# A change to a kernel

A Trainium2 kernel in raw Bass. Each change is traced through the code before it is run; then its result is given, and at the end why.

## The inputs

From the reference program:

~~~python
D_MODEL = 1024
BATCH = 1
SEQ = 512
DEPTH = 2
GRID_W = 64
CTX_LEN = 256
A_WIDTH = 512
B_WIDTH = 512
A_CONV = 3
B_CONV = 31
AB_IN = 3 * A_WIDTH + 2 * B_WIDTH
AB_OUT = A_WIDTH + B_WIDTH
N_HEADS = 16
N_KV_HEADS = 4
HEAD_DIM = 64
Q_GROUP = N_HEADS // N_KV_HEADS
Q_W = N_HEADS * HEAD_DIM
KV_W = N_KV_HEADS * HEAD_DIM
WINDOW = 128
BLOCK = 128
ROPE_THETA = 10000.0
D_FF = 2816
FFN_CONV = 3
EPS = 1e-6
NEG_INF = -1e30
N_EVEN = (DEPTH + 1) // 2
N_ODD = DEPTH // 2
DEPTH_2 = 1
SSM_D_INNER = D_MODEL
SSM_HEAD_DIM = 64
SSM_HEADS = SSM_D_INNER // SSM_HEAD_DIM
SSM_GROUPS = 4
SSM_D_STATE = 128
SSM_CONV = 4
SSM_CHUNK = 128
SSM_CONV_DIM = SSM_D_INNER + 2 * SSM_GROUPS * SSM_D_STATE
SB_HEAD_DIM = 128
SB_HEADS = 4
SB_QBLK = 128
NSA_HEAD_DIM = 64
NSA_Q_HEADS = 8
NSA_KV_HEADS = 2
CMP_STRIDE = 16
CMP_LEN = 2 * CMP_STRIDE
SEL_BLOCK = 64
N_SEL = 8
WINDOW_2 = 512
NSA_QBLK = 32
D_FF_2 = 11 * D_MODEL // 4
NORM_EPS = 1e-6
NEG = -1e30
BIG = 1e30
D_IN = sum(IN_SPLIT_SIZES)
def setup_inputs(seed=0):
    out = dict(first_inputs(seed))
    for name, value in second_inputs(seed + 1).items():
        if name != "x":
            out[name + "_2"] = value
    return out
def setup_inputs(seed=0):
    import zlib
    import numpy as np
    out = dict(_drawn_inputs(seed))
    spreads = {}
    factors = {'norm_mix': 3.835,
     'norm_ffn': 4.564,
     'conv_b_bias': 31.07,
     'ln_b_gain': 64.0,
     'ln_b_bias': 64.0,
     'sinks': 64.0,
     'ssm_conv_b_2': 6.137,
     'ssm_norm_2': 4.276,
     'cmp_pos_k_2': 64.0,
     'cmp_pos_v_2': 35.92,
     'post_mix_norm_2': 3.132,
     'pre_ffn_norm_2': 3.379,
     'ffn_conv_b_2': 6.973,
     'post_ffn_norm_2': 47.838,
     'cmp_w1_k_2': 4.29,
     'cmp_w2_k_2': 4.15}
    for name, (base, spread) in spreads.items():
        noise = np.random.default_rng([zlib.crc32(name.encode()), seed]).standard_normal(out[name].shape)
        drawn = base * np.exp(spread * noise) if base else spread * noise
        out[name] = __import__('jax').numpy.asarray(drawn.astype(out[name].dtype))
    for name, factor in factors.items():
        out[name] = (out[name] * factor).astype(out[name].dtype)
    return out
~~~

## The kernel

This version passes the check below. Parts that the changes do not touch are left out, as marked.

~~~python
import numpy as np
import concourse.bass as bass
from concourse import mybir
from concourse.alu_op_type import AluOpType as ALU
ACT = mybir.ActivationFunctionType
F32 = mybir.dt.float32
F32R = mybir.dt.float32r
AX = mybir.AxisListType
P = 128
D = 1024
KD = D // P
TX, TC = 512, 256
TALL = TX + TC
SEG_BOTH = ((0, TX), (TX, TC))
# ... lines 15 to 22 left out
SLOT = 8 * P
# ... lines 24 to 26 left out
BLK = 128
# ... lines 28 to 50 left out
    at, out = 0, {}
    for name, width in table:
# ... lines 53 to 70 left out
    def wait_ge(self, sem, value):
        if self.passed.get(id(sem), 0) < value:
            self.eng.wait_ge(sem, value)
            self.passed[id(sem)] = value
class Signal:
# ... lines 76 to 81 left out
    def tick(self, *keys, bank=None, by=1):
        self.count += by
        for key in keys:
            assert self.values.get(key, self.count) == self.count, (self.name, key)
            self.values[key] = self.count
        if bank is not None:
            self.emptied[bank] = (self.name, self.count)
        return self.sem, by
# ... lines 90 to 95 left out
        self.first, self.end, self.at = 0, 8, 0
        self.held, self.place = [None] * 8, {}
# ... lines 98 to 100 left out
    def take(self, key, n=1, at=None):
        i = at
        if i is None:
            i = (self.at + n - 1) // n * n
            if i < self.first or i + n > self.end:
                i = (self.first + n - 1) // n * n
            self.at = i + n
        before = [b for b in self.held[i:i + n] if b is not None]
        self.held[i:i + n] = [key] * n
        assert key not in self.place, key
        self.place[key] = i
        return [self.empty(b) for b in dict.fromkeys(before)]
# ... lines 113 to 117 left out
def build(nc, dram, out, known):
    V, S, T, G = nc.vector, nc.scalar, nc.tensor, nc.gpsimd
# ... lines 120 to 132 left out
    NRAW, NHALF = 3, 3
# ... lines 134 to 141 left out
    def place(name, cols, dt=F32, at=None):
        where = free_at[0] if at is None else at
        assert where + 4 * cols <= top, (name, where + 4 * cols - top)
        if at is None:
            free_at[0] = (where + 4 * cols + 31) // 32 * 32
        return nc.alloc_sbuf_tensor_at(name, [P, cols], dt, offset=where)[:, :]
    def tiles(ap, width):
        return ap.rearrange("p (k t) -> p k t", t=width)
    def param(name, i=0, n=1):
        at, _ = PCOL[name]
        return params[:, at + i:at + i + n]
    def const(name):
        at, n = CCOL[name]
# ... lines 155 to 157 left out
    def heads(ap, width=SSM_P):
        return ap.rearrange("p (h w) -> p h w", w=width)
    def per_head(ap, width=SSM_P):
        return ap.unsqueeze(2).broadcast_to([P, ap.shape[1], width])
# ... lines 162 to 166 left out
    xall = tiles(place("xall", KD * TALL), TALL)
    h_at = free_at[0]
    h_hi = tiles(place("h_hi", KD * TALL, F32R), TALL)
    h_lo = tiles(place("h_lo", KD * TALL, F32R), TALL)
# ... lines 171 to 177 stand in the diff
    PAD = 15
    UW = TALL + 4 * PAD
    CW = UW - 2 * PAD
    ya_hi = tiles(place("ya_hi", 4 * TALL, F32R, at=arena), TALL)
    ya_lo = tiles(place("ya_lo", 4 * TALL, F32R, at=arena + 16 * TALL), TALL)
    upad = tiles(place("upad", 4 * UW, at=arena + 32 * TALL), UW)
    conv = tiles(place("conv", 4 * CW, at=arena + 32 * TALL + 16 * UW), CW)
    yb_hi = tiles(place("yb_hi", 4 * TALL, F32R, at=h_at), TALL)
    yb_lo = tiles(place("yb_lo", 4 * TALL, F32R, at=h_at + 16 * TALL), TALL)
# ... lines 187 to 191 left out
    for layer, width in ((0, TALL), (1, TX)):
        g_of.append((tiles(place(f"g_hi{layer}", G_TILES * width, F32R, at=arena), width),
                     tiles(place(f"g_lo{layer}", G_TILES * width, F32R, at=arena + 4 * G_TILES * width), width)))
    free_at[0] = arena
    qT = tiles(place("qT", 8 * TX), TX)
    kT = tiles(place("kT", 2 * TALL), TALL)
# ... lines 198 to 280 left out
    params_in, consts_in, x_in = signal("params_in"), signal("consts_in"), signal("x_in")
    raw_in = [signal(f"raw_in{i}") for i in range(NRAW)]
    mod_first_in = [signal(f"mod_first_in{i}") for i in range(4)]
    mod_ring_in = [signal(f"mod_ring_in{i}") for i in range(2)]
# ... lines 285 to 290 left out
    mean_made, spread, mod_turned = signal("mean_made"), signal("spread"), signal("mod_turned")
# ... lines 292 to 299 left out
    normed, tapped, gated = signal("normed"), signal("tapped"), signal("gated")
# ... lines 301 to 303 left out
    banks = Banks(known, signals)
    def ps(key, n=1):
# ... lines 306 to 311 stand in the diff
        _, kt, n = WEIGHTS[pieces[i][0]]
        return kt * n
    def ffn_order():
        done, order = 0, []
        for part, (t0, count) in enumerate(PARTS):
# ... lines 317 to 321 left out
    def part_of(t):
        return next(p for p, (t0, n) in enumerate(PARTS) if t0 <= t < t0 + n)
    def down_piece(name, base, part, m):
        return (name, base * 16 + part * 8 + m) if part < 2 else (name + "_end", base * 8 + m)
    def acts_of(what, hi, lo, n=KD):
# ... lines 327 to 378 left out
    def steps(work, n=1):
        for _ in range(n):
            next(work, None)
# ... lines 382 to 408 left out
    def tensor_program():
# ... lines 410 to 419 left out
        def take(key, n=1, at=None):
            for event in banks.take(key, n, at):
                pe.wait_ge(*event)
            return ps(key, n)
# ... lines 424 to 466 left out
        def pair_product(keys, acts, segs):
            begun = [(key, take(key, 2), *piece(*key)) for key in keys]
            for _, dst, hi, lo in begun:
                for k, (a_hi, _, made) in enumerate(acts):
                    pe.wait_ge(*hi_made[made])
                    for t0, n in segs:
                        T.matmul(dst[:, t0:t0 + n], hi[:, k, :], a_hi[:, t0:t0 + n], start=k == 0, stop=False)
                        T.matmul(dst[:, t0:t0 + n], lo[:, k, :], a_hi[:, t0:t0 + n], start=False, stop=False)
            for key, dst, hi, _ in begun:
                for k, (_, a_lo, made) in enumerate(acts):
                    pe.wait_ge(*lo_made[made])
                    for t0, n in segs:
                        ins = T.matmul(dst[:, t0:t0 + n], hi[:, k, :], a_lo[:, t0:t0 + n], start=False, stop=k == 7)
                ins.then_inc(*product_done.tick(key))
        def mean_of_squares(what, segs):
            blocks = (segs[-1][0] + segs[-1][1]) // P
            dst = take(("norm", what))
# ... lines 484 to 491 left out
                               start=True, stop=True)
# ... lines 493 to 503 stand in the diff
                    cols = slice(g // 2 * 256, (g // 2 + 1) * 256)
                    for k in range(4):
# ... lines 506 to 512 stand in the diff
                for j in range(4):
                    ins = T.matmul(dst[:, 2 * j:2 * j + 2], mod_row[:, j * P:(j + 1) * P], pick, start=True, stop=True)
                ins.then_inc(*mod_turned.tick((layer, chunk)))
                yield
        def add_gated(name, base, part, acts, segs):
            for m in range(KD):
                key = down_piece(name, base, part, m) if part is not None else (name, m)
                dst = take(key, 2)
                product(*key, acts, segs, dst)
        def ffn(name, down, base, acts, segs, what, g, work=None):
            for kind, i in ffn_order():
                if kind == "up":
                    if i == 0:
                        pair_product([(name, base * 44 + side * FFT) for side in range(2)], acts, segs)
                    for side in range(2):
                        key = (name, base * 44 + side * FFT + i)
# ... lines 529 to 535 stand in the diff
                                              for t in range(t0, t0 + n)], segs)
# ... lines 537 to 543 left out
        def apply(u):
# ... lines 545 to 547 left out
            for j, (_, n, v) in enumerate(u.keys):
# ... lines 549 to 554 left out
        pe.wait_ge(*consts_in["all"])
# ... lines 556 to 563 stand in the diff
            pe.wait_ge(*tapped["conv_b", 3])
# ... lines 565 to 569 left out
            ins.then_inc(*mean_made.tick(what))
# ... lines 571 to 585 stand in the diff
            begun.append((take(("out_ab", m), 2), *piece("out_ab", m)))
            half_product(begun[m], ya, 0, SEG_BOTH)
        for m in range(NHALF):
# ... lines 589 to 594 stand in the diff
        ffn("up", "down", 0, acts_of("ffn0", h_hi, h_lo), SEG_BOTH, "g0", g_of[0], mod_work)
        mean_of_squares("mix1", SEG_BOTH)
        pe.wait_ge(*tables_in["all"])
        h = acts_of("mix1", h_hi, h_lo)
        pair_product((("qk", 8), ("qk", 9)), h, SEG_BOTH)
# ... lines 600 to 828 left out
        for _ in scan_work:
# ... lines 830 to 833 left out
        pe.wait_ge(*dist_in["all"])
# ... lines 835 to 874 left out
        for _ in merge_work:
# ... lines 876 to 888 left out
        for kind, i in ffn_order():
# ... lines 890 to 902 left out
    def scalar_program():
        n_cast = [0]
        def casts(name, idx):
            while n_cast[0] < min(number[name, idx] + NHALF, len(pieces)):
                i = n_cast[0]
                n_cast[0] += 1
                size = piece_size(i)
                act.wait_ge(*raw_in[i % NRAW][i])
                if i >= NHALF:
                    act.wait_ge(*product_done[pieces[i - NHALF]])
                S.copy(w_hi[i % NHALF][:, 0:size], raw[i % NRAW][:, 0:size]).then_inc(*weight_hi.tick(i))
        def square(what, k, src, width):
            before = NORMS.index(what) - 1
            if k == 0:
                if before >= 0:
                    act.wait_ge(*mean_made[NORMS[before]])
                S.activation(sq_sum[:, 0:width], src, ACT.Square).then_inc(*squared.tick((what, k)))
                return
            if k > 3:
                act.wait_ge(*summed[what, k - 3])
            S.activation(scratch[k % 3][:, 0:width], src, ACT.Square).then_inc(*squared.tick((what, k)))
        def root(what, width):
            act.wait_ge(*mean_made[what])
# ... lines 926 to 932 stand in the diff
                    cols = slice(t0, t0 + n)
                    act.wait_ge(*normed[what, k, who])
                    S.activation(h_hi[:, k, cols], h_full[:, k, cols], ACT.Identity,
                                 bias=mods[layer][:, part * 8 + k, who:who + 1]
                                 ).then_inc(*hi_made.tick((what, k, who), *([(what, k)] if who + 1 == len(segs) else [])))
        def round_plain(what):
            root(what, TX)
            for k in range(KD):
# ... lines 941 to 957 stand in the diff
        def feed_forward(name, down, base, segs, what, g, conv_w, conv_b, shifts, gate_side, func, g_free,
                         after_down, work=None):
            width = segs[-1][0] + segs[-1][1]
            centre = shifts.index(0)
            bias = {}
            for kind, t in ffn_order():
                if kind == "down":
                    after_down(t)
                    continue
                for side in range(2):
                    key = (name, base * 44 + side * FFT + t)
                    tile, slot = side * FFT + t, (2 * t + side) % 5
                    casts(*key)
# ... lines 971 to 977 left out
                    S.activation(scratch[slot][:, 0:width], ps(key, 2)[:, 0:width], ACT.Identity,
# ... lines 979 to 985 stand in the diff
                act.wait_ge(*gated[what, t])
                if t < G_TILES:
                    act.wait_ge(*g_free)
# ... lines 989 to 1001 stand in the diff
            yield
# ... lines 1003 to 1020 left out
        def outcome(u, last):
            o = psum[0:HD, 7 * 512:8 * 512].rearrange("p (h q) -> p h q", q=P)
            act.wait_ge(*applied[u.tag, u.n, len(u.keys) - 1])
# ... lines 1024 to 1054 stand in the diff
            if t >= 2:
# ... lines 1056 to 1073 stand in the diff
                long_gate(t)
# ... lines 1075 to 1085 stand in the diff
            S.activation(scratch[t], scratch[t], ACT.Silu, scale=param("ln_g", t), bias=param("ln_b", t)
                         ).then_inc(*activated.tick(("yb", t)))
            act.wait_ge(*activated["yb", t])
# ... lines 1089 to 1095 stand in the diff
            if part == 2:
                act.wait_ge(*lo_made["g0", FFT - 1])
            gated_sums("down", 0, part, TALL, "mix1" if part == 2 else None)
        feed_forward("up", "down", 0, SEG_BOTH, "g0", g_of[0], "conv_ffn", None, [1, 0, -1], 1, ACT.Silu,
                     product_done["out_ab", KD - 1], after_down0, mod_work)
        act.wait_ge(*product_done["down_end", KD - 1])
        for dst, name in ((rope_rot, "rope_rot"), (cos_t, "cos"), (sin_t, "sin"), (window, "window")):
            at, n = CCOL[name]
            S.dma_start(dst, dram["consts"][:, at:at + n]).then_inc(*tables_in.tick("all" if name == "window" else name, by=16))
        round_modulated("mix1", 1, 0, SEG_BOTH)
        act.wait_ge(*lo_made["mix1", KD - 1])
        for p, i in enumerate(ROPE_ORDER):
            casts("qk", i)
# ... lines 1109 to 1114 left out
            if i >= 8:
                S.copy(kT[:, i - 8, TX:TALL], ps(("qk", i), 2)[:, TX:TALL]
# ... lines 1117 to 1130 left out
        for n in range(len(window_units) + 1):
# ... lines 1132 to 1150 left out
            if behind:
# ... lines 1152 to 1155 left out
                base, blk = 4 * behind.gp, behind.blk
# ... lines 1157 to 1172 left out
        S.dma_start(dram["x_spill"].rearrange("k p t -> p k t"), xall[:, :, 0:TX]
                    ).then_inc(*x_stored.tick("all", by=16))
# ... lines 1175 to 1186 left out
        act.wait_ge(*x_stored["all"])
# ... lines 1188 to 1242 left out
        S.activation(tmp64, tmp64, ACT.Ln, bias=1.0).then_inc(*exped.tick("dt_ln"))
        S.activation(a_neg, param("a_log", 0, 16), ACT.Exp).then_inc(*exped.tick("a"))
        for name, dst in (("cmp_dist", cd_t), ("cmp_valid", cv_t)):
            at, n = CCOL[name]
            S.dma_start(dst.rearrange("p b n -> p (b n)"), dram["consts"][:, at:at + n]
                        ).then_inc(*sparse_in.tick("all" if name == "cmp_valid" else name, by=16))
        def scan_between():
# ... lines 1250 to 1258 left out
            for which in range(2):
# ... lines 1260 to 1262 left out
                S.dma_start(w2, dram[f"cmp_w2_{which}"]).then_inc(*w2_in.tick(which, by=16))
                S.dma_start(pos, dram[f"cmp_pos_{which}"]).then_inc(*pos_in.tick(which, by=16))
# ... lines 1265 to 1270 left out
                def load_w1(quarter):
                    S.dma_start(w1[quarter % 2].rearrange("p l o -> p (l o)"),
                                dram[f"cmp_w1_{which}"][:, quarter * 1024:(quarter + 1) * 1024]
                                ).then_inc(*w1_in[quarter % 2].tick((which, quarter), by=16))
# ... lines 1275 to 1360 left out
        for _ in scan_work:
# ... lines 1362 to 1364 left out
        at, n = CCOL["dist"]
        S.dma_start(dist, dram["consts"][:, at:at + n]).then_inc(*dist_in.tick("all", by=16))
        act.wait_ge(*lo_made["ssm"])
        def merge(m, n):
            q = merge_no[m, n]
            casts("gate", 8 * n + m)
            act.wait_ge(*product_done["gate", 8 * n + m])
            if q >= 2:
                act.wait_ge(*combined[("merge", *merges[q - 2])])
            S.activation(scratch[3 + q % 2][:, 0:TX], ps(("gate", 8 * n + m)), ACT.Sigmoid
                         ).then_inc(*evacuated.tick(("gate", m, n), bank=("gate", 8 * n + m)))
# ... lines 1376 to 1404 left out
        for _ in merge_work:
# ... lines 1406 to 1417 left out
        S.dma_start(x2, dram["x_spill"].rearrange("k p t -> p k t")).then_inc(*x_back.tick("all", by=16))
# ... lines 1419 to 1430 left out
        def after_down2(part):
            for m in range(KD):
# ... lines 1433 to 1438 left out
                elif part == 2:
# ... lines 1440 to 1442 left out
                    square("post_ffn", m, y2[:, m, :], TX)
# ... lines 1444 to 1446 left out
        root("post_ffn", TX)
        act.wait_ge(*added["post_ffn", KD - 1])
        S.dma_start(out.rearrange("k p t -> p k t"), x2).then_inc(*out_stored.tick("all", by=16))
        act.wait_ge(*out_stored["all"])
    def vector_program():
        def sum_square(what, k, width):
            if k == 0:
                return
            dve.wait_ge(*squared[what, k])
            if k == 1:
                dve.wait_ge(*squared[what, 0])
            else:
                dve.wait_ge(*summed[what, k - 1])
            V.tensor_tensor(sq_sum[:, 0:width], sq_sum[:, 0:width], scratch[k % 3][:, 0:width], ALU.add
                            ).then_inc(*summed.tick((what, k)))
        def invert(what, width):
            sum_square(what, KD - 1, width)
            dve.wait_ge(*rooted[what])
# ... lines 1465 to 1478 stand in the diff
                    cols = slice(t0, t0 + n)
                    V.scalar_tensor_tensor(h_full[:, k, cols], xall[:, k, cols], gain[:, k, who:who + 1],
                                           factor[:, cols], ALU.mult, ALU.mult
# ... lines 1482 to 1487 stand in the diff
                    dve.wait_ge(*hi_made[what, k, who])
                    ins = V.scalar_tensor_tensor(h_lo[:, k, cols], h_full[:, k, cols],
                                                 mod[:, part * 8 + k, who:who + 1], f32(h_hi[:, k, cols]),
                                                 ALU.add, ALU.subtract)
                ins.then_inc(*lo_made.tick((what, k)))
        def plain_norm(what, src, name):
            factor = invert(what, TX)
            for k in range(KD):
                V.scalar_tensor_tensor(h2_full[:, k, :], src(k), param(name, k), factor[:, 0:TX], ALU.mult,
                                       ALU.mult).then_inc(*normed.tick((what, k),
                                                                       bank=("spread", what) if k == KD - 1 else None))
            for k in range(KD):
                dve.wait_ge(*hi_made[what, k])
# ... lines 1501 to 1508 stand in the diff
                V.tensor_tensor(mods[layer][:, chunk * 4:chunk * 4 + 4, :],
                                ps(("mod", layer, chunk))[:, 0:8].rearrange("p (c w) -> p c w", w=2), bias,
                                ALU.add).then_inc(*mod_made.tick((layer, chunk), bank=("mod", layer, chunk)))
                yield
        def side_taps(key, src, segs, taps, shifts, dst, bank=None):
            dve.wait_ge(*centred[key])
            n_tap = sum(shift != 0 for shift in shifts)
            for tap, shift in zip(taps, shifts):
# ... lines 1517 to 1519 left out
                for who, (t0, n) in enumerate(segs):
                    to = slice(t0 + max(shift, 0), t0 + n + min(shift, 0))
                    of = slice(t0 + max(-shift, 0), t0 + n + min(-shift, 0))
                    last = n_tap == 0 and who + 1 == len(segs)
# ... lines 1524 to 1526 left out
                if n_tap:
                    dve.wait_ge(*tapped[key, shift, len(segs) - 1])
        def feed_forward(name, base, segs, what, g, conv_w, shifts, gate_side, after_down, work=None):
            width = segs[-1][0] + segs[-1][1]
            for kind, t in ffn_order():
                if kind == "down":
                    after_down(t)
                    continue
                for side in range(2):
                    key = (name, base * 44 + side * FFT + t)
                    tile = side * FFT + t
# ... lines 1538 to 1544 stand in the diff
                V.tensor_tensor(value, value, gate, ALU.mult).then_inc(*gated.tick((what, t)))
# ... lines 1546 to 1552 stand in the diff
                key = down_piece(name, base, part, m) if part is not None else (name, m)
                dve.wait_ge(*product_done[key])
                if part:
                    dve.wait_ge(*added[down_piece(name, base, part - 1, m)])
                for who, (t0, n) in enumerate(segs):
                    cols = slice(t0, t0 + n)
                    V.scalar_tensor_tensor(xall[:, m, cols], ps(key, 2)[:, cols],
                                           mods[layer][:, gate * 8 + m, who:who + 1], xall[:, m, cols], ALU.mult,
                                           ALU.add).then_inc(*added.tick(*([key] if who + 1 == len(segs) else [(key, who)]),
# ... lines 1562 to 1567 stand in the diff
            for part in range(2):
# ... lines 1569 to 1576 left out
        def divide(u, gate=None, valid=None):
# ... lines 1578 to 1582 left out
            if gate is not None:
                V.tensor_tensor(rec, rec, gate, ALU.mult).then_inc(*softened.tick(("gated", *me)))
                dve.wait_ge(*softened["gated", *me])
            for i in range(4):
                last = i == 3 and valid is None
# ... lines 1588 to 1613 left out
        V.memset(cond_w, 0.0).then_inc(*cleared.tick("cond_w"))
# ... lines 1615 to 1626 stand in the diff
                            ALU.mult, ALU.add).then_inc(*tapped.tick(("conv_b", t, 0)))
# ... lines 1628 to 1634 left out
        def long_gate(t):
            dve.wait_ge(*product_done["in_ab", 12 + t])
# ... lines 1637 to 1641 left out
            for who, (t0, n, shift) in enumerate(u_cols):
                V.tensor_tensor(u_padded[:, t0 + shift:t0 + shift + n], ps(("in_ab", 12 + t), 2)[:, t0:t0 + n],
                                scratch[4][:, t0:t0 + n], ALU.mult
# ... lines 1645 to 1662 stand in the diff
            V.tensor_tensor(y, ca, y, ALU.mult).then_inc(*gated.tick(("ya", t)))
            steps(taps, 2)
# ... lines 1665 to 1671 stand in the diff
                for _ in taps:
# ... lines 1673 to 1678 left out
        for _ in taps:
            pass
        dve.wait_ge(*mean_made["ln_mean"])
        for t in range(4):
            for who, (t0, n, shift) in enumerate(conv_cols):
                c = conv[:, t, t0 + shift:t0 + shift + n]
                dve.wait_ge(*tapped["conv_b", t])
# ... lines 1686 to 1693 stand in the diff
                dve.wait_ge(*combined["centred", t])
# ... lines 1695 to 1698 left out
            if t:
                dve.wait_ge(*hi_made["yb", t - 1])
                V.tensor_tensor(yb_lo[:, t - 1, :], scratch[t - 1], f32(yb_hi[:, t - 1, :]), ALU.subtract
# ... lines 1702 to 1708 stand in the diff
                     lambda part: add_gated("down", 0, part, 0, 5, SEG_BOTH, "mix1" if part == 2 else None), mod_work)
        modulated_norm("mix1", "norm_mix", 1, 0, SEG_BOTH)
        dve.wait_ge(*tables_in["all"])
# ... lines 1712 to 1729 left out
        for n in range(len(window_units) + 1):
# ... lines 1731 to 1764 left out
            if behind:
# ... lines 1766 to 1771 left out
                base, at = 4 * behind.gp, slice(behind.blk * BLK, (behind.blk + 1) * BLK)
# ... lines 1773 to 1781 left out
        factor = invert("final", TX)
# ... lines 1783 to 1791 left out
        dve.wait_ge(*x_stored["all"])
# ... lines 1793 to 1815 left out
                V.tensor_tensor(s[:, 0:BLK], s[:, 0:BLK], const("before"), ALU.mult).then_inc(*masked.tick(("sb", i, kb)))
# ... lines 1817 to 1819 left out
                V.tensor_tensor(wgt[:, kb, 0:BLK], wgt[:, kb, 0:BLK], const("before"), ALU.mult
                                ).then_inc(*masked.tick(("sbw", i, kb)))
# ... lines 1822 to 1976 left out
        for _ in scan_work:
# ... lines 1978 to 1980 left out
        dve.wait_ge(*dist_in["all"])
        dve.wait_ge(*sparse_in["all"])
        def merge(m, n):
# ... lines 1984 to 1988 left out
            dve.wait_ge(*evacuated["gate", m, n])
# ... lines 1990 to 2041 left out
        for _ in merge_work:
# ... lines 2043 to 2054 left out
        def add_normed(what, name, squares):
            factor = invert(what, TX)
            for k in range(KD):
# ... lines 2058 to 2062 left out
                dve.wait_ge(*x_back["all"])
                V.tensor_tensor(x2[:, k, :], x2[:, k, :], t, ALU.add).then_inc(*added.tick((what, k)))
                if squares and k:
                    sum_square(squares, k - 1, TX)
        add_normed("post_mix", "post_mix", "pre_ffn")
        plain_norm("pre_ffn", lambda k: x2[:, k, :], "pre_ffn")
        def after_down(part):
            for m in range(KD):
# ... lines 2071 to 2076 left out
                if part == 2 and m:
                    sum_square("post_ffn", m - 1, TX)
        feed_forward("up2", 0, SEG_X, "g2", (g2_hi, g2_lo), "conv_ffn2", [2, 1, 0], 0, after_down)
        add_normed("post_ffn", "post_ffn", None)
    def gpsimd_program():
        for i in range(len(pieces)):
            size, q = piece_size(i), i % NHALF
            pool.wait_ge(*weight_hi[i])
# ... lines 2085 to 2092 stand in the diff
                sp.wait_ge(*weight_lo[i - NRAW])
            nc.sync.dma_start(raw[i % NRAW][:, 0:piece_size(i)], dram[name][idx]
                              ).then_inc(*raw_in[i % NRAW].tick(i, by=16))
# ... lines 2096 to 2125 left out
    for base in (0, HD):
# ... lines 2127 to 2149 left out
def kernel(**inputs):
# ... lines 2151 to 2201 left out
    for n, width in PARAM_COLS:
# ... lines 2203 to 2221 left out
    for final in (False, True):
        known["final"] = final
        nc = bacc.Bacc("TRN2", target_bir_lowering=False, num_devices=1)
        dram = {n: nc.dram_tensor(f"in_{n}", list(v.shape), F32, kind="ExternalInput").ap()
                for n, v in arrays.items()}
        dram["x_spill"] = nc.dram_tensor("x_spill", [KD, P, TX], F32, kind="Internal").ap()
# ... lines 2228 to 2232 left out
~~~

## The check

Each version is built for the chip and then run in the instruction-level simulator with its race detector on. The run must end, and the outputs must be finite and agree with the reference within bounds. A version can fail by a data race, a semaphore race, a deadlock, NaN or inf, wrong values, a read of memory that it has not written, or a refusal by the build. The simulator fills memory that was never written with NaN and refuses most reads of bytes that still belong to an earlier tile.

## Change 1, to the kernel above

~~~diff
--- before.py
+++ after.py
@@ -171,7 +171,8 @@
     arena = free_at[0]
     h_full = tiles(place("h_full", KD * TALL, at=arena - 4 * KD * TALL), TALL)
     MOD_FIRST = 16
-    mod_first = [place(f"mod_first{i}", SLOT, at=h_at + 4 * SLOT * i) for i in range(MOD_FIRST)]
+    mod_first = [place(f"mod_first{i}", SLOT, at=(arena if i < 12 else h_at - 48 * SLOT) + 4 * SLOT * i)
+                 for i in range(MOD_FIRST)]
     mod_ring = [place(f"mod_ring{i}", SLOT, at=top // 32 * 32 - 4 * SLOT * (2 - i)) for i in range(2)]
     def mod_piece(q):
         return mod_first[q] if q < MOD_FIRST else mod_ring[q % 2]
@@ -306,6 +307,10 @@
         i = banks.place[key]
         return psum[:, i * 512:(i + n) * 512]
     pieces, number = [], {}
+    ROWS = ((2, 3, 0, 1, *range(4, 12)), tuple(range(12)))
+    def mod_weights(q):
+        layer, place_no = q // 48, q % 48 // 4
+        return layer * 48 + ROWS[layer][place_no] * 4 + q % 4
     def mod_in(q):
         return mod_first_in[q // 4][q // 4 * 4 + 3] if q < MOD_FIRST else mod_ring_in[q % 2][q]
     def piece_size(i):
@@ -493,11 +498,11 @@
             ins.then_inc(*spread.tick(what))
         def adaln(layer, turns):
             pick = const("pick")
-            for chunk in range(12):
+            for place_no, chunk in enumerate(ROWS[layer]):
                 for g in range(4):
-                    q = layer * 48 + chunk * 4 + g
+                    q = layer * 48 + place_no * 4 + g
                     if g == 0:
-                        dst = take(("mod", layer, chunk), at=turns[chunk % len(turns)])
+                        dst = take(("mod", layer, chunk), at=turns[place_no % len(turns)])
                         pe.wait_ge(*hi_made["cond"])
                     pe.wait_ge(*mod_in(q))
                     w = mod_piece(q).rearrange("p (k n) -> p k n", n=256)
@@ -506,7 +511,7 @@
                         ins = T.matmul(dst[32 * k:32 * k + 32, cols], cw[:, g % 2 * 4 + k, :], w[:, k, :],
                                        start=g % 2 == 0, stop=g % 2 == 1)
                     ins.then_inc(*product_done.tick(("mod", q)))
-                    if g < 3:
+                    if g == 1:
                         yield
                 yield
                 pe.wait_ge(*mod_row_made[layer, chunk])
@@ -529,7 +534,7 @@
                         if i:
                             product(*key, acts, segs, take(key, 2))
                         if work:
-                            steps(work, 1 + i % 2)
+                            steps(work)
                 else:
                     t0, n = PARTS[i]
                     add_gated(down, base, i, [(g[0][:, t % G_TILES, :], g[1][:, t % G_TILES, :], (what, t))
@@ -556,8 +561,8 @@
         pe.wait_ge(*cleared["mean_ones"])
         banks.only(0, 4)
         mod_work = adaln(0, (6, 7))
-        steps(mod_work, 20)
         mean_of_squares("mix0", SEG_BOTH)
+        steps(mod_work, 12)
         h = acts_of("mix0", h_hi, h_lo)
         def mean_of_channels(what, src, made):
             dst = take(what, 2, at=U_BANK)
@@ -571,15 +576,17 @@
         for kind, t in IN_ORDER:
             if (kind, t) == ("long", 0):
                 pair_product((("in_ab", 12), ("in_ab", 16)), h, SEG_BOTH)
-                steps(mod_work, 4)
                 continue
             for idx in (12 + t, 16 + t) if kind == "long" else (4 + t, 8 + t, t):
                 product("in_ab", idx, h, SEG_BOTH, take(("in_ab", idx), 2))
-                steps(mod_work, 2)
+                if kind == "short":
+                    steps(mod_work)
         mean_of_channels("ln_mean", conv, lambda t: tapped["conv_b", t])
         ya = acts_of("ya", ya_hi, ya_lo, 4)
         yb = acts_of("yb", yb_hi, yb_lo, 4)
+        steps(mod_work, 4)
         mean_of_channels("ln_var", upad, lambda t: squared["ln", t])
+        steps(mod_work, 3)
         banks.only(0, 6)
         begun = []
         for m in range(NHALF):
@@ -589,6 +596,7 @@
             half_product(begun[m], yb, 4, SEG_BOTH).then_inc(*product_done.tick(("out_ab", m)))
         for m in range(NHALF, KD):
             product("out_ab", m, ya + yb, SEG_BOTH, take(("out_ab", m), 2))
+            steps(mod_work)
         banks.only(0, 6)
         mean_of_squares("ffn0", SEG_BOTH)
         mod_work = adaln(1, (6, 7, 6, 7, 6, 7, 6, 7, 6, 6, 6, 6))
@@ -926,7 +934,8 @@
             S.activation(rms[:, 0:width // P], ps(("norm", what))[:, 0:width // P], ACT.Sqrt,
                          bias=param("eps")).then_inc(*rooted.tick(what, bank=("norm", what)))
         def round_modulated(what, layer, part, segs):
-            root(what, segs[-1][0] + segs[-1][1])
+            if what != "mix0":
+                root(what, segs[-1][0] + segs[-1][1])
             act.wait_ge(*mod_made[layer, 2 * part + 1])
             for k in range(KD):
                 for who, (t0, n) in enumerate(segs):
@@ -941,17 +950,18 @@
                 act.wait_ge(*normed[what, k])
                 S.copy(h2_hi[:, k, :], h2_full[:, k, :]).then_inc(*hi_made.tick((what, k)))
         def adaln(layer):
-            for chunk in range(12):
+            for place_no, chunk in enumerate(ROWS[layer]):
                 for g in range(4):
-                    q = layer * 48 + chunk * 4 + g
+                    q = layer * 48 + place_no * 4 + g
                     if q >= MOD_FIRST and q + 2 < 96:
                         act.wait_ge(*product_done["mod", q])
-                        S.dma_start(mod_ring[q % 2], dram["mod"][q + 2]).then_inc(*mod_ring_in[q % 2].tick(q + 2, by=16))
-                    if g < 3:
+                        S.dma_start(mod_ring[q % 2], dram["mod"][mod_weights(q + 2)]
+                                    ).then_inc(*mod_ring_in[q % 2].tick(q + 2, by=16))
+                    if g == 1:
                         yield
                 act.wait_ge(*product_done["mod", q])
-                if (layer, chunk) != (0, 0):
-                    act.wait_ge(*mod_turned[(layer, chunk - 1) if chunk else (0, 11)])
+                if layer or place_no:
+                    act.wait_ge(*mod_turned[(layer, ROWS[layer][place_no - 1]) if place_no else (0, 11)])
                 S.copy(mod_row, ps(("mod", layer, chunk))).then_inc(*mod_row_made.tick((layer, chunk)))
                 yield
                 yield
@@ -979,7 +989,7 @@
                                  scale=param(conv_w, (base * 3 + centre) * 44 + tile), **bias
                                  ).then_inc(*centred.tick(key))
                     if work:
-                        steps(work, 1 + t % 2)
+                        steps(work)
                 gate, value = (scratch[(2 * t + side) % 5][:, 0:width] for side in (gate_side, 1 - gate_side))
                 act.wait_ge(*tapped[(name, base * 44 + gate_side * FFT + t)])
                 S.activation(gate, gate, func).then_inc(*activated.tick((what, t)))
@@ -989,13 +999,15 @@
                 else:
                     act.wait_ge(*product_done[down_piece(down, base, part_of(t - G_TILES), KD - 1)])
                 S.copy(g[0][:, t % G_TILES, 0:width], value).then_inc(*hi_made.tick((what, t)))
-        def gated_sums(name, base, part, width, what=None):
+        def gated_sums(name, base, part, width, what=None, work=None):
             for m in range(KD):
                 key = down_piece(name, base, part, m) if part is not None else (name, m)
                 casts(*key)
                 if what:
                     act.wait_ge(*added[key])
                     square(what, m, xall[:, m, 0:width], width)
+                if work and m >= NHALF:
+                    steps(work)
         def exponents(u):
             _, neg, tot, _ = small_of(u)
             yield
@@ -1024,31 +1036,30 @@
             S.copy(u.dst_hi, o).then_inc(*hi_made.tick((u.tag, u.n), *last))
         S.dma_start(params, dram["params"]).then_inc(*params_in.tick("all", by=16))
         S.dma_start(consts, dram["consts"][:, 0:resident]).then_inc(*consts_in.tick("all", by=16))
-        S.dma_start(xall, dram["x"].rearrange("k p t -> p k t")).then_inc(*x_in.tick("all", by=16))
         act.wait_ge(*params_in["all"])
         act.wait_ge(*cleared["cond_w"])
         S.activation(cw[:, :, 0:2], param("cond", 0, 2 * KD).rearrange("p (k w) -> p k w", w=2), ACT.Silu
                      ).then_inc(*hi_made.tick("cond"))
+        act.wait_ge(*consts_in["all"])
+        act.wait_ge(*x_in["all"])
+        for k in range(KD):
+            square("mix0", k, xall[:, k, :], TALL)
+        root("mix0", TALL)
+        mod_work = adaln(0)
+        steps(mod_work, 9)
+        casts("in_ab", 12)
         for q in (MOD_FIRST, MOD_FIRST + 1):
-            S.dma_start(mod_piece(q), dram["mod"][q]).then_inc(*mod_ring_in[q % 2].tick(q, by=16))
-        act.wait_ge(*consts_in["all"])
-        mod_work = adaln(0)
-        for k in range(KD):
-            steps(mod_work, 2)
-            act.wait_ge(*x_in["all"])
-            square("mix0", k, xall[:, k, :], TALL)
-        steps(mod_work, 4)
+            S.dma_start(mod_piece(q), dram["mod"][mod_weights(q)]).then_inc(*mod_ring_in[q % 2].tick(q, by=16))
+        steps(mod_work, 3)
         round_modulated("mix0", 0, 0, SEG_BOTH)
         def long_gate(t):
             casts("in_ab", 12 + t)
-            steps(mod_work, 2)
             casts("in_ab", 16 + t)
             act.wait_ge(*product_done["in_ab", 16 + t])
             if t:
                 act.wait_ge(*gated["u", t - 1])
             S.activation(scratch[4], ps(("in_ab", 16 + t), 2)[:, 0:TALL], ACT.Sigmoid
                          ).then_inc(*evacuated.tick(("gate_b", t), bank=("in_ab", 16 + t)))
-            steps(mod_work, 2)
         def short_mixer(t):
             casts("in_ab", 4 + t)
             act.wait_ge(*product_done["in_ab", 4 + t])
@@ -1056,18 +1067,18 @@
                 act.wait_ge(*gated["gc_u", t - 2])
             S.copy(scratch[t % 2], ps(("in_ab", 4 + t), 2)[:, 0:TALL]
                    ).then_inc(*evacuated.tick(("g_c", t), bank=("in_ab", 4 + t)))
-            steps(mod_work, 2)
+            steps(mod_work)
             casts("in_ab", 8 + t)
             act.wait_ge(*gated["gc_u", t])
             if t >= 2:
                 act.wait_ge(*gated["ya", t - 2])
             S.activation(scratch[2 + t % 2], ps(("in_ab", 8 + t), 2)[:, 0:TALL], ACT.Identity,
                          scale=param("conv_a", 4 + t)).then_inc(*centred.tick(("conv_a", t)))
-            steps(mod_work, 2)
+            steps(mod_work)
             casts("in_ab", t)
             act.wait_ge(*gated["ya", t])
             S.copy(ya_hi[:, t, :], ps(("in_ab", t), 2)[:, 0:TALL]).then_inc(*hi_made.tick(("ya", t)))
-            steps(mod_work, 2)
+            steps(mod_work)
         act.wait_ge(*lo_made["mix0", KD - 1])
         for kind, t in IN_ORDER:
             if kind == "long":
@@ -1075,11 +1086,13 @@
             else:
                 short_mixer(t)
         for t in range(4):
+            steps(mod_work)
             act.wait_ge(*combined["centred", t])
             S.activation(upad[:, t, 0:CW], conv[:, t, :], ACT.Square).then_inc(*squared.tick(("ln", t)))
         act.wait_ge(*mean_made["ln_var"])
         S.activation(rstd, ps("ln_var", 2)[:, 0:TALL], ACT.Sqrt, scale=2.0, bias=param("eps")
                      ).then_inc(*rooted.tick("ln", bank="ln_var"))
+        steps(mod_work, 3)
         casts("out_ab", 0)
         for t in range(4):
             act.wait_ge(*normed["ln", t])
@@ -1089,7 +1102,7 @@
             act.wait_ge(*product_done["in_ab", 3])
             S.copy(yb_hi[:, t, :], scratch[t]).then_inc(*hi_made.tick(("yb", t)))
         act.wait_ge(*lo_made["yb", 3])
-        gated_sums("out_ab", 0, None, TALL, "ffn0")
+        gated_sums("out_ab", 0, None, TALL, "ffn0", mod_work)
         mod_work = adaln(1)
         round_modulated("ffn0", 0, 3, SEG_BOTH)
         def after_down0(part):
@@ -1465,14 +1478,15 @@
             V.reciprocal(rcol[:, 0:width // P], rms[:, 0:width // P]).then_inc(*inverted.tick(what))
             dve.wait_ge(*spread[what])
             return ps(("spread", what), 2)
-        def modulated_norm(what, norm, layer, part, segs):
+        def modulated_norm(what, norm, layer, part, segs, factor=None, between=None):
             mod = mods[layer]
             n0 = PCOL[norm][0] + layer * KD
             dve.wait_ge(*mod_made[layer, 2 * part + 3])
             V.scalar_tensor_tensor(gain, mod[:, (part + 1) * 8:(part + 2) * 8, :], 1.0,
                                    params[:, n0:n0 + KD].unsqueeze(2).broadcast_to([P, KD, 2]), ALU.add,
                                    ALU.mult).then_inc(*combined.tick(("gain", what)))
-            factor = invert(what, segs[-1][0] + segs[-1][1])
+            if factor is None:
+                factor = invert(what, segs[-1][0] + segs[-1][1])
             dve.wait_ge(*combined["gain", what])
             for k in range(KD):
                 for who, (t0, n) in enumerate(segs):
@@ -1482,6 +1496,8 @@
                                            ).then_inc(*normed.tick(
                                                (what, k, who),
                                                bank=("spread", what) if (k, who) == (KD - 1, len(segs) - 1) else None))
+            if between:
+                between()
             for k in range(KD):
                 for who, (t0, n) in enumerate(segs):
                     cols = slice(t0, t0 + n)
@@ -1501,8 +1517,8 @@
                 V.tensor_tensor(h2_lo[:, k, :], h2_full[:, k, :], f32(h2_hi[:, k, :]), ALU.subtract
                                 ).then_inc(*lo_made.tick((what, k)))
         def adaln(layer):
-            for chunk in range(12):
-                for _ in range(4):
+            for chunk in ROWS[layer]:
+                for _ in range(2):
                     yield
                 bias = param("b_mod", layer * 48 + chunk * 4, 4).unsqueeze(2).broadcast_to([P, 4, 2])
                 dve.wait_ge(*mod_turned[layer, chunk])
@@ -1538,7 +1554,7 @@
                     side_taps(key, ps(key, 2), segs, [param(conv_w, (base * 3 + j) * 44 + tile) for j in range(3)],
                               shifts, scratch[(2 * t + side) % 5], bank=key)
                     if work:
-                        steps(work, 1 + t % 2)
+                        steps(work)
                 gate, value = (scratch[(2 * t + side) % 5][:, 0:width] for side in (gate_side, 1 - gate_side))
                 dve.wait_ge(*activated[what, t])
                 dve.wait_ge(*tapped[(name, base * 44 + (1 - gate_side) * FFT + t)])
@@ -1546,7 +1562,7 @@
                 dve.wait_ge(*hi_made[what, t])
                 V.tensor_tensor(g[1][:, t % G_TILES, 0:width], value, f32(g[0][:, t % G_TILES, 0:width]),
                                 ALU.subtract).then_inc(*lo_made.tick((what, t)))
-        def add_gated(name, base, part, layer, gate, segs, what=None):
+        def add_gated(name, base, part, layer, gate, segs, what=None, work=None):
             width = segs[-1][0] + segs[-1][1]
             dve.wait_ge(*mod_made[layer, 2 * gate + 1])
             for m in range(KD):
@@ -1562,6 +1578,8 @@
                                                                          bank=key if who + 1 == len(segs) else None))
                 if what and m:
                     sum_square(what, m - 1, width)
+                if work and m >= NHALF:
+                    steps(work)
         def exponents(u):
             mx, neg, _, _ = small_of(u)
             me = (u.tag, u.n)
@@ -1615,12 +1633,11 @@
         dve.wait_ge(*params_in["all"])
         dve.wait_ge(*consts_in["all"])
         mod_work = adaln(0)
-        for k in range(KD):
-            steps(mod_work, 2)
-            if k:
-                sum_square("mix0", k - 1, TALL)
-        steps(mod_work, 4)
-        modulated_norm("mix0", "norm_mix", 0, 0, SEG_BOTH)
+        for k in range(1, KD - 1):
+            sum_square("mix0", k, TALL)
+        factor = invert("mix0", TALL)
+        steps(mod_work, 6)
+        modulated_norm("mix0", "norm_mix", 0, 0, SEG_BOTH, factor, lambda: steps(mod_work, 6))
         V.memset(u_padded, 0.0).then_inc(*cleared.tick("u_padded"))
         def long_convolution(t):
             V.tensor_scalar(conv[:, t, :], u_padded[:, 0:CW], param("conv_b", t), param("conv_b_bias", t),
@@ -1645,18 +1662,17 @@
                                 ).then_inc(*gated.tick(("u", t) if who else ("u", t, 0),
                                                        bank=("in_ab", 12 + t) if who else None))
             dve.wait_ge(*gated["u", t])
-            steps(mod_work, 4)
         def short_mixer(t, taps):
             ca = scratch[2 + t % 2]
             u, y = (ps(("in_ab", i), 2)[:, 0:TALL] for i in (8 + t, t))
             dve.wait_ge(*evacuated["g_c", t])
             dve.wait_ge(*product_done["in_ab", 8 + t])
             V.tensor_tensor(u, scratch[t % 2], u, ALU.mult).then_inc(*gated.tick(("gc_u", t)))
-            steps(mod_work, 2)
+            steps(mod_work)
             steps(taps, 3)
             side_taps(("conv_a", t), u, SEG_BOTH, [param("conv_a", n * 4 + t) for n in range(3)], [1, 0, -1], ca,
                       bank=("in_ab", 8 + t))
-            steps(mod_work, 2)
+            steps(mod_work)
             steps(taps, 3)
             dve.wait_ge(*product_done["in_ab", t])
             dve.wait_ge(*tapped["conv_a", t])
@@ -1665,7 +1681,7 @@
             dve.wait_ge(*hi_made["ya", t])
             V.tensor_tensor(ya_lo[:, t, :], y, f32(ya_hi[:, t, :]), ALU.subtract
                             ).then_inc(*lo_made.tick(("ya", t), bank=("in_ab", t)))
-            steps(mod_work, 2)
+            steps(mod_work)
         taps = iter(())
         for kind, t in IN_ORDER:
             if kind == "long":
@@ -1686,8 +1702,10 @@
                 V.scalar_tensor_tensor(c, ps("ln_mean", 2)[:, t0:t0 + n], -2.0, c, ALU.mult, ALU.add
                                        ).then_inc(*combined.tick(("centred", t) if who else ("centred", t, 0),
                                                                  bank="ln_mean" if (t, who) == (3, 1) else None))
+            steps(mod_work)
         dve.wait_ge(*rooted["ln"])
         V.reciprocal(rstd, rstd).then_inc(*inverted.tick("ln"))
+        steps(mod_work, 3)
         dve.wait_ge(*inverted["ln"])
         for t in range(4):
             for who, (t0, n, shift) in enumerate(conv_cols):
@@ -1702,7 +1720,7 @@
                                 ).then_inc(*lo_made.tick(("yb", t - 1)))
         dve.wait_ge(*hi_made["yb", 3])
         V.tensor_tensor(yb_lo[:, 3, :], scratch[3], f32(yb_hi[:, 3, :]), ALU.subtract).then_inc(*lo_made.tick(("yb", 3)))
-        add_gated("out_ab", 0, None, 0, 2, SEG_BOTH, "ffn0")
+        add_gated("out_ab", 0, None, 0, 2, SEG_BOTH, "ffn0", mod_work)
         mod_work = adaln(1)
         modulated_norm("ffn0", "norm_ffn", 0, 3, SEG_BOTH)
         feed_forward("up", 0, SEG_BOTH, "g0", g_of[0], "conv_ffn", [1, 0, -1], 1,
@@ -2085,8 +2103,9 @@
             G.tensor_tensor(w_lo[q][:, 0:size], raw[i % NRAW][:, 0:size], f32(w_hi[q][:, 0:size]), ALU.subtract
                             ).then_inc(*weight_lo.tick(i))
     def sync_program():
+        nc.sync.dma_start(xall, dram["x"].rearrange("k p t -> p k t")).then_inc(*x_in.tick("all", by=16))
         for q in range(MOD_FIRST):
-            nc.sync.dma_start(mod_first[q], dram["mod"][q]).then_inc(*mod_first_in[q // 4].tick(q, by=16))
+            nc.sync.dma_start(mod_first[q], dram["mod"][mod_weights(q)]).then_inc(*mod_first_in[q // 4].tick(q, by=16))
         for i, (name, idx) in enumerate(pieces):
             if i >= NRAW:
                 sp.wait_ge(*weight_hi[i - NRAW])
~~~

### Trace

1. Hunks in order.
 - `mod_first`: pieces 0..11 move to `arena`, pieces 12..15 to `h_at`.
 - `ROWS` and `mod_weights` are new; layer 0 now takes chunks 2,3,0,1,4..11.
 - Tensor `adaln`: banks 6/7 go by `place_no`, and 5 yields per chunk become 3.
 - Tensor `ffn`: one step per side.
 - Tensor start: `mean_of_squares` moves ahead of 12 steps; steps are redistributed over in_ab, ln and out_ab.
 - Scalar: `root("mix0")` moves out of `round_modulated`, `adaln` is reordered, the x load goes to the sync queue, ring loads 16/17 come later, and steps move.
 - Vector: `modulated_norm` gains `factor` and `between`, `adaln` changes, and steps move.
 - Sync: x is loaded first, and the mod loads go through `mod_weights`.

2. Addresses. SLOT is 1024 columns, 4096 bytes. `h_hi` and `h_lo` are 8*768*4 = 24576 bytes each, so arena = h_at+49152. Pieces 0..11 fill arena..arena+49152. Piece 12 sits at h_at-49152+49152 = h_at, and piece 15 ends at h_at+16384, inside `h_hi`. `h_full` lies over `h_lo` (h_at+24576 up), so it touches no piece. The sixteen pieces do not overlap each other.

3. Who overwrites pieces early? `h_hi` is written by ScalarE after `act.wait_ge(*mod_made[layer, 2 * part + 1])`, which is mod_made[0,1]. Chunk 1 has place 3, q = 12..15. mod_made[0,1] follows mod_turned[0,1], a later matmul than all reads of q 0..15, and the Trainium skill (TensorE page) says matmuls start and complete in program order. `ya_hi`, `upad` and `conv` in the arena are written after that too: Vector writes `conv` after `between`, whose 6 steps include mod_made[0,0] and [0,1], and ScalarE writes `ya_hi` and `upad` after its own wait on mod_made[0,1]. Closed. Other names in the omitted placement lines cannot be checked. The names in early use (cw, scratch, sq_sum, mod_row) also serve during the ffn, while `g_of` occupies the arena from its base.

4. Weight index. q=0: place 0, row 2, dram piece 8. q=12: place 3, row 1, piece 4. q=16: place 4, row 4, piece 16. q=95: layer 1, row 11, piece 95. The chunk key on all three engines comes from the same ROWS, and the bias uses `chunk * 4`. The previous-row wait is `ROWS[layer][place_no - 1]`, or (0,11) at the start of layer 1, which is indeed the last chunk of layer 0. Consistent.

5. Is the gain computed before its rows? Part 0 reads mods columns 8..15, chunks 2 and 3. Vector's 6 steps make exactly these, and `mod_made[layer, 2 * part + 3]` has value 2. The shift columns 0..7 come from chunks 0 and 1: ScalarE waits for [0,1], and Vector's `h_lo` reads them after `hi_made`, which follows that wait. Normalisation up to `h_full` needs no shift. Closed.

6. Can the opening deadlock? ScalarE: squares 0..7, root, 9 steps, casts, loads 16/17, 3 steps. Vector: sums 1..6, invert (sum 7, rooted, reciprocal, spread), 6 steps, norm, 6 steps. TensorE: mean, spread, then 12 steps. ScalarE's root needs only mean_made; TensorE's spread needs only Vector's inverse. Place 2 takes bank 6 after mod_made[0,2], place 3 takes bank 7 after mod_made[0,3]; both fall in Vector's first six steps. Places 2 and 3 are then turned while Vector finishes `normed`. ScalarE's casts cover the first three pieces, with no product wait, and the sync queue has no wait before those loads. No cycle.

7. Step totals for layer 0: 12 chunks times 3 = 36. TensorE: 12 + 12 (four shorts) + 4 + 3 + 5 (m=3..7) = 36. ScalarE: 9+3 + 12 + 4 + 3 + 5 = 36. Vector: 6+6 + 12 + 4 + 3 + 5 = 36. Every short does one whole chunk, places 4..7. Layer 1: 2*22 = 44 steps against 36 needed, if FFT is 22 (D_FF 2816/128).

8. Phases in a short mixer: TensorE A (g0,g1) after product 4+t, B (g2,g3) after 8+t, C (turn) after t. B needs loads q+2,q+3 that ScalarE issues in its A', after the g_c copy, which needs product 4+t and, for t >= 2, gated gc_u of t-2. C needs B' (row copy), after conv_a's activation, which needs Vector's gc_u, which needs product 8+t, already issued before B. Vector's mod add comes after `ya_lo`. The tile for in_ab t reuses banks freed by `evacuated` g_c, before A'. The next A needs q+4,q+5 from B'. No cycle.

9. Tail. After ln_mean TensorE runs A,B,C of place 8 and A of 9. ScalarE puts A',B',C',A' before centred 0..3; Vector puts its third phase after centred 2. Centred 3 needs Vector past turned[8], which needs B' after centred 0 only. ln_var then needs all squares; ScalarE's A'(9) needs TensorE's A(9), issued before ln_var. B(9) has its loads; C(9) needs B'(9), after ln_var's root. Closed.

10. out_ab: m=3 B(10), m=4 C(10), m=5 A(11), m=6 B(11), m=7 C(11). C(10) at m=4 needs ScalarE B' at m=3, hence added[3], which Vector makes before its phase b. B(11) at m=6 needs A' at m=5 and added[5]; Vector's phase c at m=4 needs C(10), issued already. The take for m=6 needs added[3]. The three-piece cast lookahead supplies m=6 and m=7. No cycle.

11. Layer 1: TensorE step n needs ScalarE step n-1 at most, and that needs product n-1. Places 8..11 all use bank 6, so for places 9..11 A at step n needs Vector's add at n-1, which needs C at n-1 and taps of product n-1. Available. The ffn0 consumers wait on [0,7] and [0,9], all complete by then.

12. DMA waits: the four loads sharing one `mod_first_in` are awaited at the count of the last, 64, a full total. Each ring slot is refilled only after its product, with separate semaphores per slot. x on the sync queue is awaited in full by ScalarE before its squares, and Vector follows `squared`. Arguments passed to `gated_sums` and `add_gated` match their signatures.

13. No fault stands. The riskiest new access is the `h_hi` write over pieces 12..15, closed by the wait on mod_made[0,1]; the residual doubt is in the omitted placements. The forecast is a pass.

Verdict before the run: it passes the check (chance of passing: 86 in 100).

### Result

The version passed the check. It also gave the right result on a Trainium2 chip.

## Why change 1 passed

A near version failed with a data race:

~~~text
RaceCondition: Single-core race (core 0)
WRITE(h_full_53) without proper synchronization with prior op READ(mod_first8_62) which is PE instruction #53, but this WRITE is only synchronized with PE instructions through #52.
Prior Instruction I-236 :  PE Matmult wait:S[mod_first_in2]>=64 out=[dt.float32@psum_set+3072:[[4096, 32], [1, 256]]] in=[dt.float32@mod_first8_62_set:[[1024, 128], [1, 256]], dt.float32@cond_w_49_set:[[1024, 128], [1, 32]]] start_tensor_calc=True stop_tensor_calc=False tile_size=(128, 32) tile_position=(0, 0) 
[cut]
~~~

From that version to this one:

~~~diff
--- before.py
+++ after.py
@@ -172,5 +172,6 @@
     h_full = tiles(place("h_full", KD * TALL, at=arena - 4 * KD * TALL), TALL)
     MOD_FIRST = 16
-    mod_first = [place(f"mod_first{i}", SLOT, at=h_at + 4 * SLOT * i) for i in range(MOD_FIRST)]
+    mod_first = [place(f"mod_first{i}", SLOT, at=(arena if i < 12 else h_at - 48 * SLOT) + 4 * SLOT * i)
+                 for i in range(MOD_FIRST)]
     mod_ring = [place(f"mod_ring{i}", SLOT, at=top // 32 * 32 - 4 * SLOT * (2 - i)) for i in range(2)]
     def mod_piece(q):
~~~

The exposed write is VectorE's `h_full`. With chunks ordered 2, 3, 0, 1, `modulated_norm` starts it after `mod_made[0,3]`, six steps in. TensorE may still be reading places 2 and 3 (pieces 8 to 15), whose shifts are needed only later.

`h_full` covers h_at+24576 to h_at+49152. Under the near version's `at=h_at + 4 * SLOT * i`, pieces 6 to 11 lay there. Pieces 6 and 7 belong to place 1, which the wait covers; 8 to 11 do not. Piece 8, at h_at+32768, falls in the `h_full` tile k=2.

The message names this pair: `WRITE(h_full_53)` against `READ(mod_first8_62)`, PE instruction #53, with synchronisation only through #52. Its output at `psum_set+3072` is bank 6, the bank of place 2.

The changed line puts pieces 0 to 11 at `arena` and 12 to 15 at h_at to h_at+16384, under `h_hi`, so none touches `h_full`. `h_hi` is written after `act.wait_ge(*mod_made[layer, 2 * part + 1])`, which is `mod_made[0,1]`, made from place 3. In the arena, VectorE writes `conv` after `between`, which finishes that same chunk, and ScalarE writes `ya_hi` and `upad` after its own wait on `mod_made[0,1]`.

The deciding rule comes from the message: an overwrite must be synchronised with the earlier read. The Trainium skill's TensorE page adds that matmuls complete in program order, so the place 3 turn covers all sixteen reads.

The trace in hindsight. The forecast was right. Step 2 decided it: "`h_full` lies over `h_lo` (h_at+24576 up), so it touches no piece." Step 3 closed the overwrites of `h_hi` and the arena. Step 5 passed over the early `h_full` write as a matter of missing shifts, and the last step ranked `h_hi` as riskiest; the near run shows that `h_full` against pieces 8 to 11 was the sharper hazard, closed only by step 2's addresses. Steps 6 and 8 rested on the left-out piece and `IN_ORDER` tables. The pass settles the placement doubt of steps 3 and 13 and the ordering doubts of steps 6 to 11 for the checker; the separate chip run gave the right result.

To carry over. When a reordering lets a write start before later weight pieces have been read, compute the byte range of that write against each piece still unread, and move or cover every overlap by a wait that shows that piece's reads complete.
